# A change to a kernel

A Trainium2 kernel in raw Bass. Each change is traced through the code before it is run; then its result is given, and at the end why.

## The inputs

From the reference program:

~~~python
D_MODEL = 1024
BATCH = 1
SEQ = 512
DEPTH = 1
CHUNK = 64
N_META = 16
DN_HEADS = 8
DN_DK = 128
DN_DV = 256
DN_CONV = 4
DN_QK = DN_HEADS * DN_DK
DN_V = DN_HEADS * DN_DV
SB_HEADS = 8
SB_DH = 128
SB_W = SB_HEADS * SB_DH
SB_BLOCK = 128
D_FF = -(-8 * D_MODEL // (3 * 256)) * 256
PROJ_WIDTH = 2 * DN_QK + 2 * DN_V + 2 * DN_HEADS + 3 * SB_W + 2 * D_MODEL
RMS_EPS = 1e-6
L2_EPS = 1e-6
DEPTH_2 = 2
N_MIXERS = 3
GRID_W = 64
EPS = 1e-6
N_HEADS = 16
HEAD_DIM = D_MODEL // N_HEADS
N_KV_HEADS = 4
Q_BLOCK = 128
ROPE_THETA = 10000.0
HY_ORDER = 2
HY_EMB_DIM = 33
HY_FILTER_WIDTH = 64
HY_FAST_DECAY = 0.3
HY_SLOW_DECAY = 1.5
HY_TARGET = 1e-2
S5_GROUP = 16
S5_GROUPS = D_MODEL // S5_GROUP
S5_STATE = 64
S5_DT_MIN = 1e-3
S5_DT_MAX = 1e-1
D_FF_2 = 2816
_drawn_inputs = setup_inputs
def setup_inputs(seed=0):
    out = dict(first_inputs(seed))
    for name, value in second_inputs(seed + 1).items():
        if name != "x":
            out[name + "_2"] = value
    return out
def setup_inputs(seed=0):
    import zlib
    import numpy as np
    out = dict(_drawn_inputs(seed))
    spreads = {}
    factors = {'norm_mix_gain': 3.544,
     'dn_out_norm_gain': 7.885,
     'sb_q_norm_gain': 8.0,
     'sb_k_norm_gain': 8.0,
     'norm_ffn_gain': 3.778,
     'norm1_g_2': 5.568,
     'norm2_g_2': 8.0,
     'final_g_2': 2.96,
     'attn_q_gain_2': 8.0,
     'attn_k_gain_2': 8.0,
     'hy_conv_b_2': 5.709,
     'hy_f_b1_2': 4.761,
     'hy_f_b2_2': 3.686,
     'hy_f_freq_2': 8.0,
     'ffn_conv_b_2': 8.0}
    for name, (base, spread) in spreads.items():
        noise = np.random.default_rng([zlib.crc32(name.encode()), seed]).standard_normal(out[name].shape)
        drawn = base * np.exp(spread * noise) if base else spread * noise
        out[name] = __import__('jax').numpy.asarray(drawn.astype(out[name].dtype))
    for name, factor in factors.items():
        out[name] = (out[name] * factor).astype(out[name].dtype)
    return out
~~~

## The kernel

This version passes the check below. Parts that the changes do not touch are left out, as marked.

~~~python
from contextlib import ExitStack
import numpy as np
import concourse.bass as bass
from concourse import mybir
F32 = mybir.dt.float32
F32R = mybir.dt.float32r
ALU = mybir.AluOpType
ACT = mybir.ActivationFunctionType
AX = mybir.AxisListType
ds = bass.ds
P = 128
D = 1024
KD = D // P
SEQ = 512
META = 16
T = META + SEQ
TH = T // 2
NT = SEQ // P
# ... lines 19 to 21 left out
KF = DFF // P
# ... lines 23 to 27 left out
HALF = P // 2
QH, KVH, HD = 16, 4, 64
ORDERS = 2
EMB, FW = 33, 64
C_DQ, C_DK, C_DV, C_DZ = 0, 1024, 2048, 4096
# ... lines 33 to 101 left out
def build(nc, A, out, stop=None):
    ctx = ExitStack()
    with ctx:
# ... lines 105 to 185 left out
        S = fresh("S", HEADS, DV)
# ... lines 187 to 263 left out
        ZL = at("ZL", [KD, SEQ], work, dtype=F32R)
        ZH = at("ZH", [KD, SEQ], work + KD * SEQ, dtype=F32R)
# ... lines 266 to 292 left out
        ps = ctx.enter_context(nc.psum_tensor("ps", [P, 8, 512], F32))
        def half(b, m=P):
            return ps[0:m, b:b + 2, 0:TH]
        first, second = slice(0, HALF), slice(HALF, P)
# ... lines 297 to 301 left out
        split_ready = sem("split_ready")
        split_first = sem("split_first")
        acc_half = sem("acc_half")
        acc_ready = sem("acc_ready")
        split_x = sem("split_x")
# ... lines 307 to 310 left out
        acc_free = [sem(f"acc_free{b}") for b in range(2)]
# ... lines 312 to 315 left out
        n_sq, n_add, n_sum, n_rs, n_out = sem("n_sq"), sem("n_add"), sem("n_sum"), sem("n_rs"), sem("n_out")
# ... lines 317 to 338 left out
        y_dft, y_zc, y_x, y_cb, y_y, y_inv, y_z = sem("y_dft"), sem("y_zc"), sem("y_x"), sem("y_cb"), sem("y_y"), sem("y_inv"), sem("y_z")
# ... lines 340 to 342 left out
        class Gemm:
            slabs = evacs = 0
            landed = [0, 0]
            def __init__(self, src, nslab, kt, width=256, pair=False, parts=1):
                self.src, self.nslab, self.kt, self.width, self.pair = src, nslab, kt, width, pair
                self.s0, self.u0, self.f0 = Gemm.slabs, 2 + 2 * Gemm.slabs, Gemm.evacs
                self.turn = R if pair else 2 * R
                self.mid = (kt + 1) // 2
# ... lines 351 to 358 left out
            def view(self, r):
                return raw[:, self.slot(r), 0:self.kt * self.width].rearrange("p (k n) -> p k n", k=self.kt)
            def half(self, u, part):
                return spl[:, u % 2, part, 0:self.kt * P].rearrange("p (k n) -> p k n", k=self.kt)
# ... lines 363 to 368 left out
            def last(self, r):
                return self.u0 + (4 * (r // 2) + 2 + r % 2 if self.pair else 2 * r + 1) + 1
            def ready(self, t):
                return self.u0 + (t + 1) * (2 if self.pair else 1)
            def free(self, t):
                return (self.f0 + t) // 2 + 1
            def freed(self, t):
                return self.free(t) + 1
            def buf(self, t):
                return (self.f0 + t) % 2
# ... lines 379 to 389 left out
        dn_qk = Gemm(w_cols(w_in, C_DQ), 8, KD)
        dn_v = Gemm(w_cols(w_in, C_DV), 8, KD)
        dn_z = Gemm(w_cols(w_in, C_DZ), 8, KD)
        sb_qk = Gemm(w_cols(w_in, C_SQ), 8, KD)
        sb_v = Gemm(w_cols(w_in, C_SV), 4, KD)
        gate_dn = Gemm(w_cols(w_in, C_GD), 4, KD)
        branch_dn = Gemm(w_half_rows(A["w_branch_dn"][0]), 8, KD, pair=True)
        gate_sb = Gemm(w_cols(w_in, C_GS), 4, KD)
        branch_sb = Gemm(w_cols(A["w_branch_sb"][0], 0), 4, KD)
        mix_out = Gemm(w_cols(A["w_out"][0], 0), 4, KD)
        ffn_in = Gemm(w_gate_up(A["w_ffn_in"][0]), KF, KD, parts=2)
        ffn_out = Gemm(w_half_rows(A["w_ffn_out"][0]), 8, KF // 2, pair=True)
        def turns_of(gm):
            return [(n, range(min(R, gm.nslab - n * R))) for n in range(-(-gm.nslab // R))]
        def groups(eng, gm):
            n = gm.nslab // R
            if n > 1:
                with eng.Fori(0, n) as i:
                    yield i, range(R)
            elif n:
                yield 0, range(R)
            if gm.nslab % R:
                yield n, range(gm.nslab % R)
        def products(pe, dst, w, x, first=True, final=True):
            pe.matmul(dst, w[0], x[0], start=first, stop=False)
            pe.matmul(dst, w[0], x[1], start=False, stop=False)
# ... lines 416 to 422 stand in the diff
            pe.wait_ge(acc_free[b], i * (gm.turn // 2) + gm.free(t))
# ... lines 424 to 431 stand in the diff
                        mm = products(pe, ps[:, 2 * b + h, 0:TH], w, [y[:, h * TH:(h + 1) * TH] for y in tok],
                                      k == 0, k == gm.kt - 1)
                else:
                    mm = products(pe, ps[:, 2 * b, :], w, tok, k == 0, k == gm.kt - 1)
# ... lines 436 to 441 stand in the diff
            return ap.unsqueeze(1).broadcast_to([ap.shape[0], n, ap.shape[1]])
        gq_k = Gemm(w_cols(A["attn_w_qkv_2"][0], QH * HD), 1, KD)
        gq_v = Gemm(w_cols(A["attn_w_qkv_2"][0], (QH + KVH) * HD), 1, KD)
        gq_q = Gemm(w_cols(A["attn_w_qkv_2"][0], 0), 4, KD)
        GQ_TILES = [(gq_k, t, KD + t) for t in range(2)] + [(gq_q, t, t) for t in range(KD)]
        PAIRS, FIRST_Q, AHEAD = QH // 2, 2, 4
        STEPS = PAIRS * NT
        def late_tile(e):
            n = AHEAD + e // NT
            return n if n < len(GQ_TILES) else None
        gq_out = Gemm(w_cols(A["attn_w_o_2"][0], 0), 4, KD)
        fc_in, fc_out = [None, None], [None, None]
        def conv_ffn(l):
            fc_in[l] = Gemm(w_gate_up(A["ffn_w_up_2"][l]), KF, KD, parts=2)
            fc_out[l] = Gemm(w_half_rows(A["ffn_w_down_2"][l]), 8, KF // 2, pair=True)
        conv_ffn(0)
        hy_in = Gemm(w_cols(A["hy_w_in_2"][0], 0), 12, KD)
        hy_out = Gemm(w_cols(A["hy_w_out_2"][0], 0), 4, KD)
        conv_ffn(1)
        t_fwd = at("t_fwd", [2, NT, SEQ // 2], hy_in.slot(10) * SLOT)
        t_inv = at("t_inv", [2, 2, SEQ], hy_in.slot(11) * SLOT)
        def taken(eng, gm, i, t):
            eng.wait_ge(acc_free[gm.buf(t)], i * (gm.turn // 2) + gm.freed(t))
        def acc_in(eng, gm, i, t):
            eng.wait_ge(acc_ready, i * (2 * R) + gm.ready(t))
            return gm.buf(t)
        LN_EXP, SILU = "natural_log_exp_and_others", "silu_and_others"
        def norm_act(act, u, x, n, shift=None, hi=True, tile=None):
# ... lines 470 to 485 left out
            if u:
                act.wait_ge(n_out, KD * u)
# ... lines 488 to 495 left out
        def norm_first_pe(pe):
            for k in range(KD):
                pe.wait_ge(n_sq, k + 1)
                for h in range(2):
                    mm = pe.matmul(ps[:, 6 + h, 0:TH], ones[:, :], NSQ[:, k % 2, h * TH:(h + 1) * TH],
# ... lines 501 to 509 left out
            dve.drain()
            x = NSQ[:, 0, 0:SEQ]
            dve.tensor_tensor(x, x, ps[:, 1 + k % 2 * 2, :], ALU.add).then_inc(n_add, 1)
        def norm_dve(dve, u, x, gain, n, shift=None):
            hi_all, lo_all, y_all = normed(n)
            def lo(k):
                dve.wait_ge(n_hi, KD * u + k + 1)
                y = y_all[:, k, :]
                if shift:
                    ins = dve.scalar_tensor_tensor(lo_all[:, k, :], y, shift(k), hi_all[:, k, :], ALU.add, ALU.subtract)
                else:
                    ins = dve.tensor_tensor(lo_all[:, k, :], y, hi_all[:, k, :], ALU.subtract)
                ins.then_inc(n_out, 1)
            dve.wait_ge(n_rs, u + 1)
            for k in range(KD):
                dve.scalar_tensor_tensor(y_all[:, k, :], x(k), gain(k), NRS[:, 0:n], ALU.mult, ALU.mult).then_inc(n_y, 1)
                if k:
                    lo(k - 1)
            lo(KD - 1)
        def shift_of(l, n):
            return lambda k: mod[:, l, n * 3 * KD + k:n * 3 * KD + k + 1]
        def shift_dve(dve, u, l, n):
            norm_dve(dve, u, lambda k: H[:, k, META:T], lambda k: gsc[:, l, n, k:k + 1], SEQ, shift_of(l, n))
        def head_pe(pe, gm, i, t, n):
            pe.wait_ge(h_sq, n + 1)
            pe.wait_ge(h_rs, n + 1)
# ... lines 536 to 548 stand in the diff
            if after:
                turns = [(i, range(R)) for i in range(gm.nslab // R)]
            else:
                turns = groups(pe, gm)
            for i, slabs in turns:
                for u, r, m in gm.units(len(slabs)):
                    t, q = u // 2, u % 2
                    b = gm.buf(t)
                    if ready and u < 2:
                        pe.wait_ge(*ready(q))
                    pe.wait_ge(split_first, i * (2 * R) + (gm.u0 + u + 1))
                    if q == 0:
                        pe.wait_ge(acc_free[b], i * (gm.turn // 2) + gm.free(t))
                    for k in range(gm.kt):
                        if k == gm.mid:
                            pe.wait_ge(split_ready, i * (2 * R) + (gm.u0 + u + 1))
                        mm = products(pe, ps[:, 2 * b, :], halves_of(gm, u, k), x(q * gm.kt + k),
                                      q + k == 0, q == 1 and k == gm.kt - 1)
                        if k == gm.mid - 1:
                            mm.then_inc(acc_half, 1)
                    mm.then_inc(acc_ready, 1)
                    if after and q:
                        after(i * R + t)
        def pool_split(pool, gm):
            for i, slabs in turns_of(gm):
                seen = set()
                for u, r, m in gm.units(len(slabs)):
# ... lines 576 to 579 left out
                    first, second = slice(0, gm.mid), slice(gm.mid, gm.kt)
                    old = acc_ready if gm.kt > KD and i == 0 and u < 2 else acc_half
                    pool.wait_ge(old, i * (2 * R) + (gm.u0 + u - 1))
                    pool.tensor_copy(hi[:, first, :], w[:, first, :])
                    pool.drain()
                    pool.tensor_tensor(lo[:, first, :], w[:, first, :], hi[:, first, :], ALU.subtract).then_inc(split_first, 1)
                    pool.wait_ge(acc_ready, i * (2 * R) + (gm.u0 + u - 1))
                    pool.tensor_copy(hi[:, second, :], w[:, second, :])
                    pool.drain()
                    pool.tensor_tensor(lo[:, second, :], w[:, second, :], hi[:, second, :], ALU.subtract).then_inc(split_ready, 1)
# ... lines 590 to 604 left out
        LAST_ODD = [2 * hy_out.buf(0), 2 * hy_out.buf(1), 1, 3]
# ... lines 606 to 618 left out
        ADA_WITH = {gate_sb: 2, branch_sb: 2, mix_out: 3, ffn_in: 2, ffn_out: 3}
        ada_base, n_ada = {}, 0
        for gm, n in ADA_WITH.items():
# ... lines 622 to 624 left out
        ADA_TURN = R * ADA_WITH[ffn_in]
# ... lines 626 to 661 left out
        def _(sp):
# ... lines 663 to 666 left out
            for gm in plan:
                def load(i, r):
# ... lines 669 to 672 left out
                    if gm in ada_base:
                        if r or not isinstance(i, int) or i:
                            for c in ada_units(gm, r - 1):
                                if c == 0:
                                    sp.wait_ge(acc_ready, gate_sb.u0)
                                ada_load(sp, i, c)
                        elif gm is not gate_sb:
# ... lines 680 to 682 left out
                def reread(i, r):
                    sp.wait_ge(split_ready, i * (2 * R) + (gm.last(r - 2) if r >= 2 else gm.last(r + 2) - 2 * R))
                if gm is hy_out:
                    sp.wait_ge(split_ready, hy_in.last(10))
                    sp.dma_start(t_fwd[:, :, :, :].rearrange("p s k n -> p (s k n)"), A["t_fwd"]).then_inc(table_full, 16)
                    sp.wait_ge(split_ready, hy_in.last(11))
# ... lines 689 to 692 left out
                for r in range(min(R, gm.nslab)):
                    if gm.s0 + r >= 2:
                        sp.wait_ge(split_ready, done[gm.s0 + r - 2])
                    if gm is hy_out and r == 1:
                        sp.wait_ge(y_inv, UNITS * NT)
                    load(0, r)
                if gm is ffn_out:
                    for r in range(R, 2 * R):
                        sp.wait_ge(split_ready, gm.last(r - 2))
# ... lines 702 to 704 left out
                elif turns > 1:
# ... lines 706 to 713 left out
        def _(pool):
            pool.sem_inc(split_ready, 2)
            pool.sem_inc(split_first, 2)
# ... lines 717 to 736 left out
            pool_split(pool, dn_qk)
# ... lines 738 to 768 left out
            for gm in (gate_dn, branch_dn, gate_sb, branch_sb, mix_out, ffn_in, ffn_out):
# ... lines 770 to 773 left out
            for gm in (gq_k, gq_v, gq_q):
# ... lines 775 to 810 left out
            pool_split(pool, hy_in)
# ... lines 812 to 829 left out
            for gm in (hy_out, fc_in[1], fc_out[1]):
                pool_split(pool, gm)
        @block.tensor
        def _(pe):
            pe.sem_inc(acc_ready, 2)
            pe.sem_inc(acc_half, 2)
            pe.sem_inc(vt_ready, 4)
            pe.sem_inc(ada_red, 2)
            pe.sem_inc(l2_sum, 2)
            pe.sem_inc(h_sum, 2)
            pe.wait_ge(x_in, 48)
            pe.wait_ge(table_in, 16)
            for k in range(KD):
                if k >= 2:
                    pe.wait_ge(t_done, 2 * (k - 1))
                for n in range(NT):
                    mm = pe.transpose(ps[:, k % 2, n * P:(n + 1) * P], xt[:, n, k * P:(k + 1) * P], ident)
                mm.then_inc(t_ready, 1)
                pe.transpose(ps[:, 2 + k % 2, 0:META], mt[:, k * P:(k + 1) * P], ident[0:META, 0:META])\
                    .then_inc(t_ready, 1)
            norm_first_pe(pe)
            pe.wait_ge(small_in, 16 * POOL_SMALL)
            pe.wait_ge(act_small_in, 16 * ACT_SMALL)
            for n in range(PT):
                mm = pe.transpose(ps[:, 4 + n // 4, n % 4 * P:(n % 4 + 1) * P], prow[:, n, :], ident)
            mm.then_inc(t_ready, 1)
# ... lines 856 to 865 stand in the diff
                    mm = products(pe, ps[0:16, 4 + h, 0:TH], [y[:, k, :] for y in (wabh, wabl)],
                                  [y[:, k, h * TH:(h + 1) * TH] for y in (HNH, HNL)], k == 0, k == KD - 1)
            mm.then_inc(ab_ready, 1)
            pe.wait_ge(ab_l, 1)
            for n in range(NT + 1):
                m, c0 = (P, META + n * P) if n < NT else (META, 0)
                pe.transpose(ps[0:m, 6, n * 16:(n + 1) * 16], abT[:, c0:c0 + m], ident[0:16, 0:16])
            pe.matmul(ps[:, 7, 0:16], ones[0:1, :], abrow[:, :], start=True, stop=True).then_inc(ab_ready, 1)
            def v_turn(i, t):
                n = i * (2 * R) + t
                src = cv[:, t % 2, :]
                pe.wait_ge(silu_done, n + 2 + 16 + 1)
                pe.wait_ge(vt_done, n * 2 + 2)
                for c in range(NT):
                    mm = pe.transpose(ps[:, 6, c * P:(c + 1) * P], src[:, META + c * P:META + (c + 1) * P], ident)
                mm.then_inc(vt_ready, 1)
                pe.transpose(ps[0:META, 7, 0:P], src[:, 0:META], ident).then_inc(vt_ready, 1)
            for i, slabs in groups(pe, dn_v):
                for r in slabs:
                    for m in range(2):
                        t = 2 * r + m
                        n = i * (2 * R) + t
                        pe_tile(pe, dn_v, i, r, m, x_all, True)
                        pe.wait_ge(l2_sq, n + 1)
                        pe.wait_ge(l2_rs, n + 1)
                        for h in range(2):
                            mm = pe.matmul(ps[:, 4 + h, 0:TH], ones[:, :], NSQ[:, t % 2, h * TH:(h + 1) * TH],
# ... lines 893 to 933 left out
            for c in range(NT):
# ... lines 935 to 951 left out
                for l in range(LEVELS - 1):
                    for g in range(2):
# ... lines 954 to 959 left out
                        for h in range(G4):
                            for q in (first, second):
# ... lines 962 to 968 left out
                    for g in range(2 if l else 0):
# ... lines 970 to 973 left out
                        for h in range(G4):
                            for q in (first, second):
# ... lines 976 to 978 left out
                    for g in range(2 if l else 0):
                        G, E, b = group[g], chunk[g], 4 * g
                        for h in range(G4):
                            for q in (first, second):
# ... lines 983 to 986 left out
                for g in range(2):
                    G, E, b = group[g], chunk[g], 4 * g
                    pe.wait_ge(E["inv"], y_step(c, l - 1))
                    for h in range(G4):
                        mm = pe.matmul(ps[first, b, h * HALF:(h + 1) * HALF], G["low"][second, h, :], G["y"][second, h, second],
# ... lines 992 to 1036 left out
            for i, slabs in groups(pe, dn_z):
                for r in slabs:
                    for m in range(2):
                        pe_tile(pe, dn_z, i, r, m, x_meta)
# ... lines 1041 to 1047 left out
            for i, slabs in groups(pe, sb_qk):
                for r in slabs:
                    for m in range(2):
                        t = 2 * r + m
                        pe_tile(pe, sb_qk, i, r, m, x_all, True)
# ... lines 1053 to 1062 left out
            for t in range(KD):
                pe_tile(pe, sb_v, 0, t // 2, t % 2, x_all, True)
# ... lines 1065 to 1076 left out
            def sb_sums(n):
# ... lines 1078 to 1081 left out
                for t, after in later.items():
                    q0, dst = SB_Q[t], sb_bank(3, t)
                    mm = pe.matmul(dst, tril, sb_cols(sbn, t), start=True, stop=not after)
                    for a in after:
                        mm = pe.matmul(dst[:, SB_Q[a] - q0:], ones[:, :], sb_cols(sbn, a), start=False, stop=a == after[-1])
# ... lines 1087 to 1089 left out
            def sb_heads(n):
                if n >= 2:
                    pe.wait_ge(sb_oc, 2 + n - 1)
                z = sbz[:, n % 3, :]
                for t in range(NT + 1):
                    if t < 2:
                        pe.wait_ge(sb_w, 2 * n + t + 1)
                    mm = pe.matmul(ps[:, 6 + n % 2, SB_Q[t]:SEQ], SV[:, SB_V[t], n * P:(n + 1) * P], sb_cols(z, t),
                                   start=t == 0, stop=t == NT)
                mm.then_inc(sb_o, 1)
            sb_logits(0)
            for n in range(HEADS):
                if n + 1 < HEADS:
                    sb_logits(n + 1)
                sb_sums(n)
                if n:
                    sb_heads(n - 1)
            sb_heads(HEADS - 1)
            pe.wait_ge(sb_oc, 2 + HEADS)
            pe_gemm(pe, gate_dn, x_meta)
            pe.wait_ge(split_x, NT)
            pe_gemm_pair(pe, branch_dn, lambda k: [y[:, :, k // 2, k % 2 * P:(k % 2 + 1) * P] for y in (VOH, VOL)])
            ada_after = lambda gm: lambda r: [ada_pe(pe, 0, c) for c in ada_units(gm, r)]
            pe_gemm(pe, gate_sb, x_meta, after=ada_after(gate_sb))
            pe.wait_ge(split_x, NT + KD)
# ... lines 1115 to 1124 stand in the diff
            pe_gemm_pair(pe, ffn_out, x_act, lambda q: (f_split, KF // (2 - q)), ada_after(ffn_out))
            norm_pe(pe, 2)
            pe.wait_ge(mod_done, 1)
            def qk_sum(n):
                pe.wait_ge(h_sq, 2 * HEADS + n + 1)
                if n >= AHEAD:
                    taken(pe, gq_q, 0, GQ_TILES[n][1])
                    bank = 7
                else:
                    pe.wait_ge(h_rs, 2 * HEADS + n + 1)
                    bank = 6
                pe.matmul(ps[:, bank, :], pair_ones, NSQ[:, n % 2, 0:SEQ], start=True, stop=True).then_inc(h_sum, 1)
            def qk_rot(n):
                pe.wait_ge(a_nrm, n + 1)
                if n:
                    pe.wait_ge(a_done, n)
                pe.matmul(ps[:, 7, :], rot, QG[:, GQ_TILES[n][2], :], start=True, stop=True).then_inc(a_rot, 1)
            def k_dup(g):
                pe.wait_ge(a_done, 1 + g // 2)
                if g >= 2:
                    pe.wait_ge(a_dupc, g - 1)
                pe.matmul(ps[:, 4 + g % 2, :], (dup0, dup1)[g % 2], QG[:, KD + g // 2, :], start=True, stop=True).then_inc(a_dup, 1)
            def q_part(n, bank, ks):
                gm, t, _ = GQ_TILES[n]
                if ks[0] == 0:
                    pe.wait_ge(split_first, gm.u0 + t + 1)
                    if n < AHEAD:
                        pe.wait_ge(acc_free[gm.buf(t)], gm.free(t))
                    else:
                        pe.wait_ge(a_done, n)
                for k in ks:
                    if k == gm.mid:
                        pe.wait_ge(split_ready, gm.u0 + t + 1)
                    mm = products(pe, ps[:, bank, :], halves_of(gm, t, k), x_hn(k), k == 0, k == KD - 1)
                    if k == gm.mid - 1:
                        mm.then_inc(acc_half, 1)
                if ks[-1] == KD - 1:
                    mm.then_inc(acc_ready, 1)
# ... lines 1163 to 1167 left out
            def scores(e):
                p, q = e // NT, e % NT
                if q == 0:
                    pe.wait_ge(a_done, FIRST_Q + p + 1)
                if e >= 2:
                    pe.wait_ge(a_e, 2 * (e - 1))
                for s in range(2):
                    x = slice(s * HD, (s + 1) * HD)
                    mm = pe.matmul(ps[:, e % 2 * 2 + s, :], QG[x, p, q * P:(q + 1) * P], KDUP[x, p // 2, :], start=True, stop=True)
                mm.then_inc(a_s, 1)
            def turn_over(e):
                for s in range(2):
                    i = 2 * e + s
                    pe.wait_ge(a_p, i + 1)
                    if i >= 2:
                        pe.wait_ge(a_tc, i - 1)
                    for kt in range(NT):
                        mm = pe.transpose(ps[:, 4 + s, kt * P:(kt + 1) * P], PB[:, e % 2, s, kt * P:(kt + 1) * P], ident)
                    mm.then_inc(a_t, 1)
            def weighted(p):
                pe.wait_ge(a_tc, 2 * NT * (p + 1))
                if p:
                    pe.wait_ge(split_x, NT + KD + p)
                for kt in range(NT):
                    for s in range(2):
                        x = slice(s * HD, (s + 1) * HD)
# ... lines 1194 to 1202 stand in the diff
            qk_rot(0)
            pe_tile(pe, gq_v, 0, 0, 1, x_hn)
            qk_rot(1)
            k_dup(0)
            q_part(2, 2 * gq_q.buf(0), range(KD))
            k_dup(1)
            k_dup(2)
            q_part(3, 2 * gq_q.buf(1), range(4))
            qk_sum(2)
            k_dup(3)
            q_part(3, 2 * gq_q.buf(1), range(4, KD))
            qk_rot(2)
            pe.wait_ge(a_dupc, KVH)
            for t in range(2):
                v_turn_over(t)
            qk_sum(3)
            taken(pe, gq_q, 0, 1)
            scores(0)
            scores(1)
            qk_rot(3)
            pe.wait_ge(sv_done, KD + 2)
            for e in range(STEPS):
                p, j, n = e // NT, e % NT, late_tile(e)
                if e + 2 < STEPS:
                    scores(e + 2)
                if j == 0 and p:
# ... lines 1229 to 1236 left out
            weighted(PAIRS - 1)
            pe.wait_ge(a_e, 2 * STEPS)
            pe_gemm(pe, gq_out, lambda k: (OGH[:, k, :], OGL[:, k, :]), lambda k: (split_x, NT + KD + k + 1))
            def pe_conv_ffn(l, u):
                norm_pe(pe, u)
                pe_gemm(pe, fc_in[l], x_hn, lambda k: (n_out, u * KD + k + 1))
                pe_gemm_pair(pe, fc_out[l], x_act, lambda q: (f_split, (l + 1) * KF + KF // (2 - q)))
            pe_conv_ffn(0, 3)
            norm_pe(pe, 4)
            pe.wait_ge(y_in, 64)
            pe.matmul(ps[0:FW, 7, :], W1[:, :], POS[:, :], start=True, stop=True).then_inc(y_mlp, 1)
            even_odd = lambda x, n: x.rearrange("p (h i e) -> p e h i", e=2, h=2)[:, n // 2, n % 2, :]
            def filter_tile(u, t, b):
                if t == 0:
                    pe.wait_ge(y_am, 1)
                    pe.wait_ge(y_w, 48 * (u + 1))
                for s in range(2):
                    mm = pe.matmul(ps[:, b + s, :], even_odd(A1[:, 1 - s, :], t), W3[:, :], start=True, stop=True)
                mm.then_inc(y_f, 1)
            def filter_norm(u, b):
                pe.wait_ge(y_n, u * NT + NT)
                for c in range(NT):
                    mm = pe.matmul(ps[:, b, c:c + 1], AS[:, c * P:(c + 1) * P], ones[:, 0:1], start=True, stop=True)
                mm.then_inc(y_f, 1)
            for i, slabs in turns_of(hy_in):
# ... lines 1262 to 1268 stand in the diff
                        if n + 1 in FILTER_AT:
                            t = FILTER_AT[n + 1]
                            if t >= 2:
                                pe.wait_ge(y_pm, t - 1)
                            filter_tile(0, t, 4 + t % 2 * 2)
                        if n == FILTER_FROM + 2 * NT:
                            filter_norm(0, 6)
            def turn_in(u):
                if u < 2:
                    pe.wait_ge(y_conv, (u + 1) * NT)
                else:
                    pe.wait_ge(y_z, (u - 1) * NT)
                if u:
                    pe.wait_ge(y_x, 2 * u)
                for t in range(NT):
                    if t >= 2:
                        pe.wait_ge(y_tc, u * NT + t - 1)
                    for c in range(NT):
                        mm = pe.transpose(ps[:, 4 + t % 2, c * P:(c + 1) * P], even_odd(U[:, u % 2 * NT + c, :], t), ident)
                    mm.then_inc(y_t, 1)
            def k_transform(u, f):
                if f:
                    pe.wait_ge(y_kc, 2 * u + 1)
                else:
                    pe.wait_ge(y_pm, (u + 1) * NT)
                    if u >= 2:
                        pe.wait_ge(y_rn, u + 1)
                        pe.wait_ge(y_z, (u - 1) * NT)
# ... lines 1297 to 1331 left out
            def inverse(u):
# ... lines 1333 to 1337 left out
                for c in range(NT):
                    if c >= 2 and u + 2 < UNITS:
                        pe.wait_ge(y_z, u * NT + c - 1)
# ... lines 1341 to 1348 left out
            taken(pe, hy_in, 2, 2 * R - 1)
            taken(pe, hy_in, 2, 2 * R - 2)
# ... lines 1351 to 1360 left out
            filter_tile(1, 3, 2)
            for u in range(UNITS - 1):
                if u:
                    z_transform(u, 0, u + 1)
                k_transform(u + 1, 0)
                if u:
                    z_transform(u, 1)
                k_transform(u + 1, 1)
                if u == 0:
                    pe.wait_ge(y_x, 2)
                    filter_norm(1, 6)
                turn_in(u + 1)
                if u + 2 < UNITS:
                    filters(u + 2)
                else:
                    z_transform(u + 1, 0)
                inverse(u)
            u = UNITS - 1
            z_transform(u, 1)
            pe.wait_ge(y_x, 2 * UNITS)
            pe.wait_ge(y_z, u * NT)
            for f in range(2):
                pe.wait_ge(y_y, 2 * u + f + 1)
                for c in range(NT):
                    for e in range(2):
                        mm = y_products(ps[:, (4 + c, LAST_ODD[c])[e], 0:SEQ // 2], c, e, f)
                    if f:
                        mm.then_inc(y_inv, 1)
            pe.wait_ge(y_z, u * NT + 1)
            pe_gemm(pe, hy_out, lambda k: (ZH[:, k, :], ZL[:, k, :]), lambda k: (split_x, NT + 2 * KD + k + 1))
            pe_conv_ffn(1, 5)
            norm_pe(pe, 6)
            for n in range(NT):
                for h in range(2):
                    pe.wait_ge(n_out, 6 * KD + (KD if n else 4 * (h + 1)))
                    if n >= 1:
                        pe.wait_ge(f_out, 2 * n + h - 1)
                    for k in range(4):
                        mm = pe.transpose(ps[:, 4 + h, k * P:(k + 1) * P], HS[:, 4 * h + k, n * P:(n + 1) * P], ident)
                    mm.then_inc(f_t, 1)
        @block.scalar
        def _(act):
            act.sem_inc(silu_done, 2)
            act.sem_inc(l2_rs, 1)
            act.sem_inc(o_rs, 1)
            act.sem_inc(h_rs, 1)
            act.sem_inc(sb_oc, 2)
            for g in range(2):
                act.sem_inc(chunk[g]["oc"], 1)
            act.dma_start(mt[:, :], A["meta_tokens"]).then_inc(x_in, 16)
            act.dma_start(square[:, :], A["t_square"]).then_inc(table_in, 16)
            act.wait_ge(cleared, 1)
            load_rows(act, act_small_in, "conv_q", tile(A["conv_q"][0]))
            load_rows(act, act_small_in, "conv_k", tile(A["conv_k"][0]))
            load_rows(act, act_small_in, "conv_v", tile(A["conv_v"][0]))
            for part in range(2):
                for name, src in (("gq", A["attn_q_gain_2"]), ("gk", A["attn_k_gain_2"])):
                    r = ROWS[name][0]
                    act.dma_start(prow[r % P:r % P + 1, r // P, part * HD:(part + 1) * HD], src).then_inc(act_small_in, 16)
# ... lines 1420 to 1428 left out
            def conv_in(gm, i, t):
                b = acc_in(act, gm, i, t)
                act.activation(split(xpad[:, t % 2, 3:3 + T]), half(2 * b), ACT.Copy).then_inc(acc_free[b], 1)
            for i, slabs in groups(act, dn_qk):
                for t in range(2 * R):
                    conv_in(dn_qk, i, t)
# ... lines 1435 to 1446 left out
            for i, slabs in groups(act, dn_v):
# ... lines 1448 to 1500 left out
            for i, slabs in groups(act, dn_z):
                for t in range(2 * R):
# ... lines 1503 to 1511 left out
                    act.activation(ZT[:, t % 2, :], ps[:, 2 * b, :], ACT.Silu).then_inc(acc_free[b], 1)
# ... lines 1513 to 1528 left out
            for i, slabs in groups(act, sb_qk):
                for t in range(2 * R):
# ... lines 1531 to 1534 left out
                    act.activation(split(QSK[:, ds(n, 1), :].rearrange("p a n -> p (a n)")), half(2 * b), ACT.Copy)\
                        .then_inc(acc_free[b], 1)
# ... lines 1537 to 1559 left out
            for t in range(KD):
# ... lines 1561 to 1563 left out
                act.activation(split(NSQ[:, t % 2, :]), half(2 * b), ACT.Copy).then_inc(acc_free[b], 1)
# ... lines 1565 to 1576 left out
            for t in range(KD):
                b = acc_in(act, gate_dn, 0, t)
                act.activation(MG[:, t, :], ps[:, 2 * b, :], ACT.Sigmoid).then_inc(acc_free[b], 1)
            for t in range(KD):
                taken(act, branch_dn, t // R, t % R)
                b = acc_in(act, gate_sb, 0, t)
                act.activation(GT[:, t, :], ps[:, 2 * b, :], ACT.Sigmoid).then_inc(acc_free[b], 1)
# ... lines 1584 to 1587 left out
            for i, slabs in turns_of(ffn_in):
                for r in slabs:
                    taken(act, ffn_in, i, 2 * r - 3)
                    b = acc_in(act, ffn_in, i, 2 * r)
                    act.activation(SG[:, r % 2, :], ps[:, 2 * b, :], ACT.Silu).then_inc(acc_free[b], 1)
                    hi_of(ffn_in, 0, i, r)
# ... lines 1594 to 1596 left out
            act.wait_ge(n_out, 3 * KD)
            def q_in(n):
# ... lines 1599 to 1603 left out
                act.activation(QG[:, place, :], x, ACT.Copy).then_inc(acc_free[b], 1)
# ... lines 1605 to 1613 left out
            def v_in(t):
                b = acc_in(act, gq_v, 0, t)
                act.activation(PTB[:, 0, 0, t, :], ps[:, 2 * b, :], ACT.Copy).then_inc(acc_free[b], 1)
# ... lines 1617 to 1662 left out
            def act_conv_ffn(l, u):
                norm_act(act, u, lambda k: H[:, k, META:T], SEQ, shift_of(l, 1), tile=residual((gq_out, hy_out)[l]))
                act.wait_ge(n_out, (u + 1) * KD)
                for i, slabs in turns_of(fc_in[l]):
# ... lines 1667 to 1676 left out
            act.wait_ge(n_out, 5 * KD)
# ... lines 1678 to 1683 left out
            for i, slabs in turns_of(hy_in):
                for t in range(2 * R):
# ... lines 1686 to 1688 left out
                    b = acc_in(act, hy_in, i, t)
                    act.activation(UP[:, t % 2, 1:SEQ + 1], ps[:, 2 * b, :], ACT.Copy).then_inc(acc_free[b], 1)
# ... lines 1691 to 1708 left out
            def skipped(u, c):
                n = u % 2 * NT + c
                if u * NT + c >= 2:
                    act.wait_ge(y_z, u * NT + c - 1)
# ... lines 1713 to 1715 left out
            def z_hi(u, c):
                n = u % 2 * NT + c
                act.wait_ge(y_z, u * NT + c + 1)
                act.activation(ZH[:, n, :], U[:, n, :], ACT.Copy).then_inc(y_hi, 1)
# ... lines 1720 to 1764 left out
        def _(dve):
            for b in range(2):
                dve.sem_inc(acc_free[b], 1)
# ... lines 1768 to 1790 left out
            for i, slabs in groups(dve, dn_qk):
                for t in range(2 * R):
                    dve.wait_ge(silu_done, i * (2 * R) + t + 1)
                    conv(dn_qk, i, t, lambda j: dcol("conv_q", i * 32 + (j * 8 + t)))
# ... lines 1795 to 1815 left out
            for i, slabs in groups(dve, dn_v):
# ... lines 1817 to 1858 left out
            kt = lambda: ps[0:m, 3:5, :].rearrange("p a (h n) -> p (a h) n", n=P)
            dve.tensor_tensor(km[:, :, :], kt(), wide(msm[:, 1, :]), ALU.mult)
# ... lines 1861 to 1878 left out
            def chunk_dve(c, more):
# ... lines 1880 to 1890 left out
                for g in range(2):
# ... lines 1892 to 1898 left out
                    dve.tensor_tensor(G["split"][second].rearrange("p s h n -> p h s n"), halves(G["lp"][second, 0, :, :]),
                                      halves(heads4(b + 2)[second]), ALU.mult).then_inc(E["lower"], 1)
# ... lines 1901 to 1922 left out
                for l in range(1, LEVELS):
                    for g in range(2):
# ... lines 1925 to 1928 left out
                        elif l < LEVELS - 1:
                            for q in (first, second):
                                ins = dve.tensor_tensor(G["y"][q, :, q], G["yp"][q], packed(b + 2)[q], ALU.subtract)
                        else:
                            ins = dve.tensor_scalar(G["y"][first, :, second], packed(b + 2)[first], -1.0, None, ALU.mult)
# ... lines 1934 to 1962 left out
            for i, slabs in groups(dve, dn_z):
# ... lines 1964 to 1973 left out
            for i, slabs in groups(dve, sb_qk):
# ... lines 1975 to 2016 left out
            for c in range(NT):
                split_tile(dve, VO[:, c, :, :], VOH[:, c, :, :], VOL[:, c, :, :]).then_inc(split_x, 1)
            for i, slabs in groups(dve, branch_dn):
                for t in slabs:
# ... lines 2021 to 2027 left out
                    dve.tensor_tensor(MG[:, n, :], ps[:, 2 * b:2 * b + 1, :], MG[:, n, :], ALU.mult).then_inc(acc_free[b], 1)
# ... lines 2029 to 2031 left out
            for k in range(KD):
                split_tile(dve, QSK[:, k, 0:SEQ], OSH[:, k, :], OSL[:, k, 0:SEQ]).then_inc(split_x, 1)
            for t in range(KD):
# ... lines 2035 to 2038 left out
                dve.tensor_tensor(GT[:, t, :], ps[:, 2 * b, :], GT[:, t, :], ALU.mult).then_inc(acc_free[b], 1)
# ... lines 2040 to 2043 left out
            def add_residual(gm, u, gate=None, before=None):
                for t in range(KD):
# ... lines 2046 to 2051 left out
                    if gate is None:
                        dve.tensor_tensor(x, x, ps[:, 2 * b, :], ALU.add).then_inc(acc_free[b], 1)
                    else:
                        dve.scalar_tensor_tensor(x, ps[:, 2 * b, :], gate(t), x, ALU.mult, ALU.add).then_inc(acc_free[b], 1)
# ... lines 2056 to 2059 left out
            def gate_up(gm, n, i, r):
                b, j, prod = acc_in(dve, gm, i, 2 * r + 1), i * R + r, ps[:, 1 + r % 2 * 2, :]
                dve.tensor_tensor(prod, SG[:, r % 2, :], ps[:, 2 * b, :], ALU.mult).then_inc(acc_free[b], 1)
# ... lines 2063 to 2065 left out
            for i, slabs in turns_of(ffn_in):
                for r in slabs:
                    for c in ada_units(ffn_in, r):
                        ada_dve(dve, i, c)
                    taken(dve, ffn_in, i, 2 * r)
                    gate_up(ffn_in, 0, i, r)
# ... lines 2072 to 2111 left out
            def heads_lo(p):
                dve.wait_ge(a_oc, p + 1)
                dve.tensor_tensor(OGL[:, p, :], ps[:, 6, :], OGH[:, p, :], ALU.subtract).then_inc(split_x, 1)
# ... lines 2115 to 2139 left out
            def dve_conv_ffn(l, u):
                shift_dve(dve, u, l, 1)
                for i, slabs in turns_of(fc_in[l]):
                    for r in slabs:
# ... lines 2144 to 2150 left out
                        dve.scalar_tensor_tensor(y[:, 0:SEQ - 1], x[:, 1:SEQ], dcol(f"fc_w{l}", j + 2 * KF), y[:, 0:SEQ - 1],
                                                 ALU.mult, ALU.add).then_inc(acc_free[b], 1)
# ... lines 2153 to 2181 left out
            def hyena_conv(i, t):
                n = i * (2 * R) + t
                taken(dve, hy_in, i, t)
# ... lines 2185 to 2219 left out
            for i, slabs in turns_of(hy_in):
# ... lines 2221 to 2257 left out
            def z_lo(u, c):
                n = u % 2 * NT + c
                dve.wait_ge(y_hi, (u - 2) * NT + c + 1)
                dve.tensor_tensor(ZL[:, n, :], U[:, n, :], ZH[:, n, :], ALU.subtract).then_inc(split_x, 1)
            def gated(u, parts):
                for c in range(NT):
# ... lines 2264 to 2270 left out
                    dve.tensor_tensor(z, y, U[:, KD + u // 2 * KD + n, :], ALU.mult).then_inc(y_z, 1)
                    if u + 2 < UNITS:
                        filter_sum(u + 2, c)
                    elif c:
# ... lines 2275 to 2306 left out
            add_residual(hy_out, 5, lambda t: mod[:, 1, 2 * KD + t:2 * KD + t + 1])
            dve_conv_ffn(1, 5)
            dve.wait_ge(n_rs, 7)
            for k in range(KD):
                dve.scalar_tensor_tensor(HS[:, k, :], H[:, k, META:T], col("final", k), NRS[:, 0:SEQ], ALU.mult, ALU.mult)\
                    .then_inc(n_out, 1)
# ... lines 2313 to 2331 left out
~~~

## The check

Each version is built for the chip and then run in the instruction-level simulator with its race detector on. The run must end, and the outputs must be finite and agree with the reference within bounds. A version can fail by a data race, a semaphore race, a deadlock, NaN or inf, wrong values, a read of memory that it has not written, or a refusal by the build. The simulator fills memory that was never written with NaN and refuses most reads of bytes that still belong to an earlier tile. The race detector takes semaphore waits and drains, with what follows from them, as order. Queue order serves between TensorE's matmuls and transposes, except in the row-tile case below; on another engine it does not order a compute instruction's write after an earlier compute instruction's read, whatever the distance. It also counts as data races, when nothing orders them, two engines on one PSUM bank and 32-partition quadrant, reads included; two matmuls from different row tiles of one tiling mode into one bank and quadrant; and two Pool instructions in which different Q7 cores both read or both write the same 16 partitions, the cores being counted from each operand's start partition. A wait on an engine's compute instruction covers its earlier compute instructions. Most reads of SBUF or PSUM bytes last written under another tensor's name are refused, padding included.

## Change 1, to the kernel above

~~~diff
--- before.py
+++ after.py
@@ -416,7 +416,7 @@
             return pe.matmul(dst, w[1], x[0], start=False, stop=final)
         def halves_of(gm, u, k):
             return gm.half(u, 0)[:, k, :], gm.half(u, 1)[:, k, :]
-        def pe_tile(pe, gm, i, r, m, x, wide_t=False, ready=None):
+        def pe_tile(pe, gm, i, r, m, x, wide_t=False):
             t = 2 * r + m
             b = gm.buf(t)
             pe.wait_ge(split_first, i * (2 * R) + (gm.u0 + t + 1))
@@ -424,8 +424,6 @@
             for k in range(gm.kt):
                 if k == gm.mid:
                     pe.wait_ge(split_ready, i * (2 * R) + (gm.u0 + t + 1))
-                if ready and t == 0:
-                    pe.wait_ge(*ready(k))
                 w, tok = halves_of(gm, t, k), x(k)
                 if wide_t:
                     for h in range(2):
@@ -436,6 +434,31 @@
                 if k == gm.mid - 1:
                     mm.then_inc(acc_half, 1)
             mm.then_inc(acc_ready, 1)
+        LAG = 3
+        def pe_tile_pair(pe, gm, x, ready, wide_t=False):
+            for step in range(gm.kt + LAG):
+                for t, k in ((0, step), (1, step - LAG)):
+                    if not 0 <= k < gm.kt:
+                        continue
+                    b = gm.buf(t)
+                    if k == 0:
+                        pe.wait_ge(split_first, gm.u0 + t + 1)
+                        pe.wait_ge(acc_free[b], gm.free(t))
+                    if k == gm.mid:
+                        pe.wait_ge(split_ready, gm.u0 + t + 1)
+                    if t == 0:
+                        pe.wait_ge(*ready(k))
+                    w, tok = halves_of(gm, t, k), x(k)
+                    if wide_t:
+                        for h in range(2):
+                            mm = products(pe, ps[:, 2 * b + h, 0:TH], w, [y[:, h * TH:(h + 1) * TH] for y in tok],
+                                          k == 0, k == gm.kt - 1)
+                    else:
+                        mm = products(pe, ps[:, 2 * b, :], w, tok, k == 0, k == gm.kt - 1)
+                    if k == gm.mid - 1:
+                        mm.then_inc(acc_half, 1)
+                    if k == gm.kt - 1:
+                        mm.then_inc(acc_ready, 1)
         def wide(ap, n=P):
             return ap.unsqueeze(2).broadcast_to([ap.shape[0], ap.shape[1], n])
         def heads_of(ap, n):
@@ -536,13 +559,14 @@
             for h in range(2):
                 mm = pe.matmul(ps[:, 6 + h, 0:TH], ones[:, :], NSQ[:, t % 2, h * TH:(h + 1) * TH], start=True, stop=True)
             mm.then_inc(h_sum, 1)
-        def pe_gemm(pe, gm, x, ready=None, after=None, tile_after=None):
-            for i, slabs in groups(pe, gm):
+        def pe_gemm(pe, gm, x, ready=None, after=None):
+            for i, slabs in (turns_of(gm) if ready else groups(pe, gm)):
                 for r in slabs:
-                    for m in range(2):
-                        pe_tile(pe, gm, i, r, m, x, False, ready)
-                        if tile_after:
-                            tile_after(2 * r + m)
+                    if ready and i + r == 0:
+                        pe_tile_pair(pe, gm, x, ready)
+                    else:
+                        for m in range(2):
+                            pe_tile(pe, gm, i, r, m, x)
                     if after:
                         after(r)
         def pe_gemm_pair(pe, gm, x, ready=None, after=None):
@@ -856,10 +880,13 @@
             x_all = lambda k: (HNH[:, k, :], HNL[:, k, :])
             x_meta = lambda k: (HNH[:, k, META:T], HNL[:, k, META:T])
             x_hn = lambda k: (HSH[:, k, :], HSL[:, k, :])
-            for i, slabs in groups(pe, dn_qk):
+            for i, slabs in turns_of(dn_qk):
                 for r in slabs:
-                    for m in range(2):
-                        pe_tile(pe, dn_qk, i, r, m, x_all, True, lambda k: (n_out, k + 1))
+                    if i + r == 0:
+                        pe_tile_pair(pe, dn_qk, x_all, lambda k: (n_out, k + 1), True)
+                    else:
+                        for m in range(2):
+                            pe_tile(pe, dn_qk, i, r, m, x_all, True)
             pe.wait_ge(wab_split, 1)
             for h in range(2):
                 for k in range(KD):
@@ -1115,10 +1142,13 @@
             pe_gemm(pe, branch_sb, lambda k: (OSH[:, k, :], OSL[:, k, 0:SEQ]), after=ada_after(branch_sb))
             pe_gemm(pe, mix_out, lambda k: (MGH[:, k, :], MGL[:, k, :]), lambda k: (merged, k + 1), ada_after(mix_out))
             norm_pe(pe, 1)
-            for i, slabs in groups(pe, ffn_in):
+            for i, slabs in turns_of(ffn_in):
                 for r in slabs:
-                    for m in range(2):
-                        pe_tile(pe, ffn_in, i, r, m, x_hn, ready=lambda k: (n_out, KD + k + 1))
+                    if i + r == 0:
+                        pe_tile_pair(pe, ffn_in, x_hn, lambda k: (n_out, KD + k + 1))
+                    else:
+                        for m in range(2):
+                            pe_tile(pe, ffn_in, i, r, m, x_hn)
                     for c in ada_units(ffn_in, r):
                         ada_pe(pe, i, c)
             x_act = lambda k: (AFH[:, k, :], AFL[:, k, :])
@@ -1194,9 +1224,7 @@
                         mm = pe.matmul(ps[x, 6, :], VG[:, kt, p // 2 * HD:(p // 2 + 1) * HD], PTB[:, p % 2, s, kt, :],
                                        start=kt == 0, stop=kt == NT - 1)
                 mm.then_inc(a_o, 1)
-            n_ready = lambda k: (n_out, 2 * KD + k + 1)
-            for t in range(2):
-                pe_tile(pe, gq_k, 0, 0, t, x_hn, ready=n_ready)
+            pe_tile_pair(pe, gq_k, x_hn, lambda k: (n_out, 2 * KD + k + 1))
             qk_sum(0)
             pe_tile(pe, gq_v, 0, 0, 0, x_hn)
             qk_sum(1)
@@ -1262,7 +1290,10 @@
                 for r in slabs:
                     for m in range(2):
                         n = i * (2 * R) + 2 * r + m
-                        pe_tile(pe, hy_in, i, r, m, x_hn, ready=lambda k: (n_out, 4 * KD + k + 1))
+                        if n == 0:
+                            pe_tile_pair(pe, hy_in, x_hn, lambda k: (n_out, 4 * KD + k + 1))
+                        elif n > 1:
+                            pe_tile(pe, hy_in, i, r, m, x_hn)
                         if n == FILTER_FROM - 5:
                             pe.wait_ge(y_sin, 1)
                             pe.matmul(ps[:, 6, :], W2[:, :], A1[0:FW, 0, :], start=True, stop=True).then_inc(y_mlp, 1)
~~~

### Trace

1. Hunks in order.
- `pe_tile` loses `ready` and its per-k wait.
- New `pe_tile_pair` interleaves tiles 0 and 1 with `LAG = 3`. It touches `spl` slots 0 and 1, banks `2*b` (and `2*b+1` when wide), and `split_first`, `split_ready`, `acc_free`, `acc_half`, `acc_ready`.
- `pe_gemm` drops `tile_after`, and with `ready` it unrolls through `turns_of` and pairs the first slab. This reaches mix_out, gq_out, fc_in and hy_out.
- dn_qk and ffn_in are unrolled and paired.
- gq_k becomes one pair call.
- hy_in pairs n == 0 and skips n == 1.

2. Loop run for kt = 8, mid = 4. Steps 0 to 2 do tile 0, k = 0, 1, 2. Step 3 does tile 0 k = 3 (acc_half +1), then tile 1 k = 0. Step 6 does tile 0 k = 6 and tile 1 k = 3 (acc_half +1). Step 7 does tile 0 k = 7 (acc_ready +1) and tile 1 k = 4. Steps 8 to 10 do tile 1 k = 5, 6, 7, ending in acc_ready +1. Each semaphore still gets tile 0's increment before tile 1's, one each. Consumer numbers such as `ready(t) = u0 + t + 1` keep their meaning.

3. Can Pool overwrite a live split? For unit 2, `pool.wait_ge(old, ... u0 + u - 1)` asks acc_half for u0+1, which is tile 0's k = 3. It then writes only the first half of slot 0, while tile 0 goes on with k >= 4. The second half waits for acc_ready u0+1, tile 0's end. Unit 3 asks acc_half u0+2, tile 1's k = 3 at step 6. Slots 0 and 1 are separate, and the Trainium skill's TensorE page has matmuls complete in program order, so these counts are sound.

4. Could tile 1's early `split_first` wait deadlock? Unit 1 asks Pool for acc_half and acc_ready of u0, both given by the previous Gemm's last unit. Both units are in slab 0 (`t = 2 * r + m`), so no further load is needed. The SP's `r == 1` wait for hy_out concerns slab 1. Tile 0 is not a condition of any of these.

5. Operand readiness of tile 1: at step s it uses k = s-3, and tile 0 already waited `ready(s)` on the same queue. At steps 8 to 10, k = 5..7 were waited for at steps 5..7. x data is covered. Accumulation groups sit in different banks (2*buf(0) against 2*buf(1), with +1 when wide), so one `start` does not clear the other's bits.

6. What else did the removed ordering give? Tile 1 used to start only after `ready(7)`. Now it starts after `ready(3)`. Every bank that tile 1 writes therefore needs a guard of its own. That is checked per call.
- dn_qk: banks 2 and 3 held input transposes. n_out > 0 follows the rs over all of H, so those had been copied out.
- mix_out: `acc_free[b]` at `free(1)` waits for branch_sb tile 7's evacuation, which needs no mix_out tile.
- ffn_in, gq_k, fc_in and hy_in: the norm's scratch reads seen are banks 1 and 3 (`ps[:, 1 + k % 2 * 2, :]`), while narrow tiles use 0 and 2. The preceding residual evacuations are counted by acc_free.
- gq_out: score banks 0 to 3 are guarded by `pe.wait_ge(a_e, 2 * STEPS)`, the same semaphore that guards their reuse in `scores`.

7. hy_out. The last inverse writes `ps[:, (4 + c, LAST_ODD[c])[e], 0:SEQ // 2]` with `LAST_ODD = [2 * hy_out.buf(0), 2 * hy_out.buf(1), 1, 3]`. So c = 0's odd half lies in tile 0's bank and c = 1's odd half lies in tile 1's bank. DVE consumes them in `gated`, whose last instruction per c increments y_z. Before the gemm stands `pe.wait_ge(y_z, u * NT + 1)`. `z_lo(u, c)` waits `(u - 2) * NT + c + 1`, and its ZL slots number 8, so u is 2 or 3 and UNITS is 4. With u = 3 the wait is y_z >= 13, which covers c = 0 only. Bank 2*buf(1) is released at y_z >= 14.

8. Does another wait before tile 1's first matmul cover c = 1?
- `acc_free[b]` at `free(1)` counts the last hy_in tile's evacuation. `taken(pe, hy_in, 2, 2 * R - 1)` already waited for that long before, and `gated` increments y_z, not acc_free, in the printed line.
- `ready(3)` is split_x >= NT + 2*KD + 4. split_x comes from z_lo in ZL order: four for unit 2, then four for unit 3. The fourth is z_lo(2, 3), made from unit 2's z. It says nothing of unit 3, c = 1.
- `split_first` for unit 1 is Pool work on weights gated by earlier acc_half and acc_ready. Pool lines 812 to 829 are left out and their waits are not seen. The visible split has no y_z wait.
- Before the change, tile 0's `ready(4)` to `ready(7)` stood ahead of tile 1. The wait at k = 5 is z_lo(3, 1), which needs y_hi from z_hi(3, 1), which needs y_z >= 14. That wait carried the order.

9. Trip by hand: PE finishes the last inverse products, sees y_z = 13 and runs tile 0 for k = 0..3 in bank 2*buf(0) once split_x reaches 20 (NT = 4, KD = 8). At step 3 it issues tile 1 k = 0 with `start` into bank 2*buf(1), all partitions, 512 columns. DVE may be in `gated(3, c=1)`, reading columns 0..255 of that bank. PE and DVE on one bank and quadrant with no order between them is a collision by the Trainium skill's PSUM page, and the start matmul may also overwrite unread sums. Exactly where z_lo(2, 3) sits on DVE is in left-out lines. It must precede z_lo(3, 0), and a place before gated's c = 1 is what the counts suggest.

10. The remaining places. Banks 1 and 3 (c = 2, 3) are not written by narrow tiles. hy_in's skipped n == 1 still runs the filter checks, after both tiles, and nothing in tile 1 waits on them. ffn_in's integer i (0..5 for 22 slabs, R = 4) matches `turns_of` on the other engines. No printed call uses `tile_after` or `ready=` with `pe_tile` any more.

11. Weighing: counts, slots and operands hold, and no deadlock appears. The fault is tile 1 of hy_out entering c = 1's bank two releases too early. An ordering-based detector should report it whatever the timing, ahead of any comparison of values. The doubt left is an unseen Pool or DVE wait. The forecast is a data race on PSUM bank 2*hy_out.buf(1).

Verdict before the run: it fails with a data race (chance of passing: 9 in 100).

### Result

The version failed with a data race.

~~~text
PsumBankConflict: PSUM bank conflict (core 0): PE WRITE(ps) and the earlier DVE READ(ps) both use PSUM bank 2, partitions 0-31, and nothing orders them: the earlier instruction is DVE instruction #1736 and engine PE is only synchronized with DVE instructions through #1734.
Prior Instruction I-24060 : DVE TensorScalarPtr out=[dt.float32@ytmp_160_set+513:[[1024, 128], [2, 256]]] in=[dt.float32@ps_set+1024:[[4096, 128], [1, 256]], dt.float32@rn_159_set+5:[[8, 128], [1, 1]], dt.float32@ytmp_160_set+513:[[1024, 128], [2, 256]]] op0=AluOpType.mult reverse0=False op1=AluOpType.add reverse1=False apply_transpose=False is_tensor_scalar_addr=False is_scalar_tensor_tensor=True is_tensor_tensor_scan=False negate_second_output=False 
Current Instruction I-15943 :  PE Matmult wait:S[acc_free1]>=131 out=[dt.float32@ps_set+1024:[[4096, 128], [1, 512]]] in=[dt.float32r@ZH_145_set:[[4096, 128], [1, 512]], dt.float32r@spl_50_set+2816:[[5632, 128], [1, 128]]] start_tensor_calc=True stop_tensor_calc=False tile_size=(128, 128) tile_position=(0, 0) 
~~~

## Trying a fix

Steps 7 to 9 found it: the `PE WRITE(ps)` on bank 2, waiting on `acc_free1`, is hy_out's tile 1; DVE #1736, reading `ps_set+1024`, belongs to `gated` c = 1. PE's coverage ends at #1734. The pre-gemm wait must count c = 1 too.

~~~diff
--- before.py
+++ after.py
@@ -1418,5 +1418,5 @@
                     if f:
                         mm.then_inc(y_inv, 1)
-            pe.wait_ge(y_z, u * NT + 1)
+            pe.wait_ge(y_z, u * NT + 2)
             pe_gemm(pe, hy_out, lambda k: (ZH[:, k, :], ZL[:, k, :]), lambda k: (split_x, NT + 2 * KD + k + 1))
             pe_conv_ffn(1, 5)
~~~

With u = 3 the wait becomes y_z >= 14, given by the product that ends `gated` c = 1, after its reads of bank 2. Both tiles then start on released banks. DVE needs inverse products already issued, and no cycle is seen. Banks 1 and 3 stay unwritten by narrow tiles. The remaining risk is `fc_in[1]`, not yet reached by the failing run, though `fc_in[0]` has the same shape and got through. Chance of passing: 92 in 100.

The patched version passed the check.

The run confirms the count of 14; it was not on a chip. The patch cures the fault but over-orders: tile 0 needs only 13, so its early products now wait for c = 1's product too. The forecast's "the product that ends `gated` c = 1" is false: `elif c:` follows that increment. Placing DVE's read in c = 1 rests partly on left-out lines. The passing run went through `fc_in[1]` as well.

## Why change 1 failed

The deciding rule, in the check's text and the Trainium skill's PSUM page, is that two engines must not meet unordered in one bank and quadrant. Before the change, tile 0's later `ready` waits, all ahead of tile 1 on one queue, carried that order. A chip is exposed too: by that page the overlap is a collision with wrong reads, and the start matmul may overwrite unread sums.

The trace in hindsight. The forecast was right, and by the true cause. Steps 7 and 8 decided it.

Step 4 is false for dn_qk, the first Gemm, in "both given by the previous Gemm's last unit": `pe.sem_inc(acc_half, 2)` and `pe.sem_inc(acc_ready, 2)` give those counts. Step 7 is false in "whose last instruction per c increments y_z": in the printed `gated`, `filter_sum(u + 2, c)` or an `elif c:` branch follows that increment. This does not change the verdict. Step 9 is false in "once split_x reaches 20" for k = 0..3: 20 is the base, k = 0 needs 21 and k = 3 needs 24, as step 8's own formula gives. Step 11 is false in "two releases too early": 13 is guaranteed and 14 needed, one release.

Step 9's place for `z_lo(2, 3)` on DVE was a guess over left-out lines, and step 8 left Pool's waits open. The message shows that no wait ordered PE behind that read, and the patched version shows that one more count of y_z is enough.

To carry over. When a change lets a tile start earlier, as interleaving does, list the waits that used to stand before its first write, and check that what remains still orders it against other engines' accesses to the PSUM bank and quadrants it writes, not only its operands and its `acc_free` count.
